# A change to a kernel

A Trainium2 kernel in Tile for eight cores. Each change is traced through the code before it is run; then its result is given, and at the end why.

## The inputs

From the reference program:

~~~python
D_MODEL = 1024
BATCH = 1
SEQ = 512
DEPTH = 2
HGRN_HEADS = 4
HGRN_DK = D_MODEL // (2 * HGRN_HEADS)
HGRN_DV = D_MODEL // (2 * HGRN_HEADS)
RET_HEADS = 4
RET_DK = D_MODEL // (2 * RET_HEADS)
RET_DV = D_MODEL // (2 * RET_HEADS)
LIN_CHUNK = 64
EVEN_COLS = [HGRN_HEADS * HGRN_DK, HGRN_HEADS * HGRN_DK, HGRN_HEADS * HGRN_DV, HGRN_HEADS * HGRN_DV,
             RET_HEADS * RET_DK, RET_HEADS * RET_DK, RET_HEADS * RET_DV, RET_HEADS * RET_DV]
EVEN_MIX_OUT = HGRN_HEADS * HGRN_DV + RET_HEADS * RET_DV
NSA_HD = 64
NSA_HEADS = D_MODEL // NSA_HD
NSA_KV_GROUPS = 2
CMP_BLOCK = 32
CMP_STRIDE = 16
SLC_BLOCK = 64
SLC_TOPN = 16
WINDOW = 512
Q_BLOCK = 128
KVW = NSA_KV_GROUPS * NSA_HD
ODD_COLS = [NSA_HEADS * NSA_HD, KVW, KVW, KVW, KVW, KVW, KVW, 3 * NSA_HEADS]
FFN_HIDDEN = ((8 * D_MODEL // 3 + 255) // 256) * 256
N_EVEN = (DEPTH + 1) // 2
N_ODD = DEPTH // 2
RMS_EPS = 1e-6
NEG_INF = -1e30
FORCE_SCORE = 1e9
kernel_name = "hgrn2_retention_nsa_hybrid"
def setup_float32(seed: int = 0) -> dict:
    key = jax.random.key(0)
    ks = jax.random.split(key, 20)
    f32 = jnp.float32
    w = lambda k, shape, fan_in: jax.random.normal(k, shape, f32) * (fan_in ** -0.5)
    gain = lambda k, shape: 1.0 + 0.02 * jax.random.normal(k, shape, f32)
    even_in = sum(EVEN_COLS)
    odd_in = sum(ODD_COLS)
    return {
        'x': jax.random.normal(ks[0], (BATCH, SEQ, D_MODEL), f32),
        'mix_norm': gain(ks[1], (DEPTH, D_MODEL)),
        'ffn_norm': gain(ks[2], (DEPTH, D_MODEL)),
        'final_norm': gain(ks[3], (D_MODEL,)),
        'even_w_in': w(ks[4], (N_EVEN, D_MODEL, even_in), D_MODEL),
        'hgrn_lower_bounds': 0.1 * jax.random.normal(ks[5], (N_EVEN + 1, HGRN_HEADS * HGRN_DK), f32),
        'hgrn_out_norm': gain(ks[6], (N_EVEN, HGRN_DV)),
        'ret_out_norm': gain(ks[7], (N_EVEN, RET_DV)),
        'even_w_out': w(ks[8], (N_EVEN, EVEN_MIX_OUT, D_MODEL), EVEN_MIX_OUT),
        'odd_w_in': w(ks[9], (N_ODD, D_MODEL, odd_in), D_MODEL),
        'cmp_pos_k': 0.1 * jax.random.normal(ks[10], (N_ODD, CMP_BLOCK, NSA_HD), f32),
        'cmp_pos_v': 0.1 * jax.random.normal(ks[11], (N_ODD, CMP_BLOCK, NSA_HD), f32),
        'cmp_w1_k': w(ks[12], (N_ODD, CMP_BLOCK * NSA_HD, NSA_HD), CMP_BLOCK * NSA_HD),
        'cmp_w2_k': w(ks[13], (N_ODD, NSA_HD, NSA_HD), NSA_HD),
        'cmp_w1_v': w(ks[14], (N_ODD, CMP_BLOCK * NSA_HD, NSA_HD), CMP_BLOCK * NSA_HD),
        'cmp_w2_v': w(ks[15], (N_ODD, NSA_HD, NSA_HD), NSA_HD),
        'odd_w_out': w(ks[16], (N_ODD, NSA_HEADS * NSA_HD, D_MODEL), NSA_HEADS * NSA_HD),
        'ffn_w_gate_up': w(ks[17], (DEPTH, D_MODEL, 2 * FFN_HIDDEN), D_MODEL),
        'ffn_w_down': w(ks[18], (DEPTH, FFN_HIDDEN, D_MODEL), FFN_HIDDEN),
    }
def setup_float32(seed=0):
    import zlib
    import numpy as np
    out = dict(_drawn_inputs(seed))
    spreads = {}
    factors = {'ffn_norm': 2.953,
     'final_norm': 9.016,
     'hgrn_lower_bounds': 8.0,
     'hgrn_out_norm': 6.027,
     'ret_out_norm': 6.029,
     'cmp_pos_k': 64.0,
     'cmp_pos_v': 8.0,
     'cmp_w1_k': 7.149,
     'cmp_w2_k': 7.677}
    for name, (base, spread) in spreads.items():
        noise = np.random.default_rng([zlib.crc32(name.encode()), seed]).standard_normal(out[name].shape)
        drawn = base * np.exp(spread * noise) if base else spread * noise
        out[name] = __import__('jax').numpy.asarray(drawn.astype(out[name].dtype))
    for name, factor in factors.items():
        out[name] = (out[name] * factor).astype(out[name].dtype)
    return out
def setup_inputs():
    return {k: jnp.asarray(v).astype(jnp.bfloat16) for k, v in setup_float32(0).items()}
~~~

## The kernel

This version passes the check below. Parts that the changes do not touch are left out, as marked.

~~~python
import numpy as np
import ml_dtypes
from concourse import bass, mybir
BF = mybir.dt.bfloat16
F32 = mybir.dt.float32
U8 = mybir.dt.uint8
ACT = mybir.ActivationFunctionType
ALU = mybir.AluOpType
AX = mybir.AxisListType
G = [list(range(8))]
NEG = -1e30
EPS = 1e-6
def input_shard_spec():
    return {
        "even_w_in": (None, None, "core_a"),
        "ffn_w_down": (None, ("core_a", "core_b", "hbm"), None),
    }
def bf16(a):
    return np.asarray(a, dtype=np.float32).astype(ml_dtypes.bfloat16)
def const_arrays():
    idx = np.arange(128)
    c = {}
# ... lines 23 to 83 left out
def kernel(tc, ins, outs):
    nc = tc.nc
    V, S, P, T, Y = nc.vector, nc.scalar, nc.gpsimd, nc.tensor, nc.sync
# ... lines 87 to 90 left out
    ) as rp, tc.psum_pool(name="ps", bufs=4) as pp:
        def sb(shape, dt, name, tag=None):
            return ap.tile(shape, dt, name=name, tag=tag or name)
        def wt(shape, dt, name):
            return wp.tile(shape, dt, name=name, tag=name)
        def tmp(shape, dt, tag, bufs=2):
            return rp.tile(shape, dt, name=tag, tag=tag, bufs=bufs)
        def ps(shape, dt=F32, tag="a"):
            return pp.tile(shape, dt, name="ps_" + tag, tag=tag)
        def dep(x, y):
            tc.add_manual_dep(
                x.ins, y.ins.name,
                mybir.DependencyInfo(mybir.DependencyClass.NoSync, mybir.DependencyReason.DATA), reason="order",
            )
        LE = "natural_log_exp_and_others"
        x_t = [sb([128, 1024], BF, "x_t%d" % i, "yr%d" % i if i < 3 else "res") for i in range(4)]
        xv = ins["x"][0].rearrange("(i p) d -> p i d", p=128)
        ident = wt([128, 128], BF, "ident")
# ... lines 109 to 123 left out
        def load_win(e, j):
            e.dma_start(
                out=win[:, j],
                in_=ins["even_w_in"][0, :, bass.ds(head * 128 + j * 512, 128)].rearrange("(k p) c -> p k c", p=128),
            )
# ... lines 129 to 148 left out
        def hold(src, *dsts):
            for d in dsts:
                V.tensor_copy(d, src[0:1, 0:1])
        def hold_ffn(src, gu, dn):
            hold(src, gu[0:1, 0, 0, 0:1], gu[0:1, 1, 0, 0:1], dn[0:1, 0, 0:1], dn[0:1, 2, 0:1])
        def load_ffn(l, after=None):
            gu = wt([128, 2, 8, 352], BF, f"gu{l}")
            dn = wt([128, 3, 1024], BF, f"dn{l}")
            if after is not None:
                hold_ffn(after, gu, dn)
            for j in range(2):
                Y.dma_start(
                    out=gu[:, j],
                    in_=ins["ffn_w_gate_up"][l, :, bass.ds(pid * 352 + j * 2816, 352)].rearrange(
                        "(k p) c -> p k c", p=128
                    ),
                )
            Y.dma_start(out=dn[:, 0:2], in_=ins["ffn_w_down"][l, 0:256, :].rearrange("(k p) c -> p k c", p=128))
            Y.dma_start(out=dn[0:96, 2], in_=ins["ffn_w_down"][l, 256:352, :])
            return gu, dn
        gu0, dn0 = load_ffn(0)
        wq = wt([128, 8, 128], BF, "wq")
        wcc = wt([128, 8, 128], BF, "wcc")
# ... lines 172 to 175 left out
        w2 = wt([128, 64], BF, "w2")
        pos = wt([32, 128], BF, "pos")
        caus = wt([128, 2, 128], BF, "caus")
        cmc = wt([128, 4, 31], BF, "cmc")
# ... lines 180 to 190 left out
        V.memset(epsc[:], EPS)
        def warm(n, rhs=None):
            rhs = wrm[:] if rhs is None else rhs
            p = ps([128, rhs.shape[-1]], F32, "b")
            for _ in range(n):
                T.matmul(p[:], ones[:, 0:128], rhs, start=True, stop=True)
# ... lines 197 to 199 left out
        V.memset(ATd[:], 0.0)
        ATo = sb([128, 2, 256], BF, "ATo")
        ATs = sb([128, 2, 128], BF, "ATs")
        m32 = sb([128, 4, 32], BF, "m32")
# ... lines 204 to 208 left out
        gix = [0, 18, 8, 26, 34]
        xnTh = [sb([128, 2, 512], BF, "xnT%d" % z, "hn%d" % z) for z in range(4)]
        xr = lambda k: xnTh[k // 2][:, k % 2]
        kq = sb([128, 2, 512], BF, "kq")
# ... lines 213 to 217 left out
        on = sb([128, 2], F32, "on")
        RP = 1024 * EPS
# ... lines 220 to 222 left out
        V.memset(epsx[:], RP)
        def sumsq(e, i, c0, c1, o):
            junk = tmp([128, 1024], BF, "junk")
            if e is S:
                S.activation(junk[:, c0:c1], x_t[i][:, c0:c1], ACT.Square, accum_out=ssx[:, o : o + 1])
            else:
                e.scalar_tensor_tensor(
                    junk[:, c0:c1], x_t[i][:, c0:c1], 1.0, x_t[i][:, c0:c1], ALU.mult, ALU.mult,
                    accum_out=ssx[:, o : o + 1],
                )
        def rstd_x(i):
            r, q = rsx[:, i : i + 1], ssx[:, i : i + 1]
            if i in (0, 2):
                if i:
                    P.tensor_scalar(r, q, ssx[:, 4:5], RP, ALU.add, ALU.add)
                else:
                    P.tensor_scalar(r, q, RP, None, ALU.add)
                P.tensor_tensor(r, r, mhalf[:, 0:1], ALU.pow)
            else:
                S.activation(r, q, ACT.Ln, bias=epsx[:])
                S.activation(r, r, ACT.Exp, scale=-0.5)
        def scale_x(i):
            V.tensor_scalar(xs[i][:], x_t[i][:], rsx[:, i : i + 1], 32.0, ALU.mult, ALU.mult)
        def xpose(z, k):
            zs = slice(z * 256, z * 256 + 256)
            pt = ps([128, 256], BF, "b" if k % 3 else "a")
            for i in range(2):
                T.transpose(pt[:, i * 128 : (i + 1) * 128], xs[2 * z + i][:, k * 128 : (k + 1) * 128], ident[:])
            if k > (5 if z else 2):
                S.activation(xr(k)[:, zs], pt[:], ACT.Copy, scale=gmf[:, k : k + 1])
            else:
                V.tensor_scalar(xr(k)[:, zs], pt[:], gmf[:, k : k + 1], None, ALU.mult)
        def clamp(o, p):
            V.tensor_scalar(o, p, -44.0, None, ALU.max)
        def sigm3(o, step, scale=1.0):
            if step == 1:
                S.activation(o, o, ACT.Ln, bias=1.0, scale=scale)
            else:
                S.activation(o, o, ACT.Exp, scale=-1.0)
        def projT(w, j0, j1, tag, rhs, kt=8):
            p = ps([j1 - j0, 512], F32, tag)
            for k in range(kt):
                T.matmul(p[:], w(k)[:, j0:j1], rhs(k), start=(k == 0), stop=(k == kt - 1))
            return p
        hz = [slice(0, 256), slice(256, 512)]
        sq = sb([128, 512], F32, "sq")
        sg = sb([128, 512], F32, "sg")
        sgn = sb([128, 512], F32, "sgn")
        hlT = sb([128, 4, 128], BF, "hlT")
        vt = sb([128, 4, 128], BF, "vt")
        qc = sb([128, 512], F32, "qc", "gqc")
        E = mybir.EngineType
        with tc.manual_schedule(engines={E.PE, E.DVE, E.Activation, E.Pool}):
            warm(10)
            sumsq(V, 0, 0, 1024, 0)
            sumsq(S, 1, 0, 1024, 1)
# ... lines 279 to 284 left out
            pgm = ps([128, 18], BF, "b")
            T.transpose(pgm[:], gmrA[:], ident[0:18, 0:18])
            V.tensor_copy(gmf[:, 0:18], pgm[:])
            sumsq(S, 3, 0, 1024, 3)
# ... lines 289 to 301 left out
            for t in range(3):
                sigm3(lbf[:, 0:1], t)
            for k in range(8):
                xpose(1, k)
                if k == 5:
                    V.tensor_scalar(lbf[:, 1:2], lbf[:, 0:1], -1.0, 1.0, ALU.mult, ALU.add)
                    V.tensor_tensor(e1[:, 3:4], lbf[:, 1:2], flags[:, 0:1], ALU.mult)
                    V.tensor_scalar(e1[:, 2:3], e1[:, 3:4], -1.0, None, ALU.mult)
                    V.scalar_tensor_tensor(e1[:, 4:5], lbf[:, 0:1], flags[:, 0:1], flags[:, 3:4], ALU.mult, ALU.add)
            def l_xpose(z):
                zs = slice(2 * z, 2 * z + 2)
                plt = ps([128, 2, 128], BF, "a")
                for i in range(2):
                    T.transpose(plt[:, i], Lf[:, (2 * z + i) * 128 : (2 * z + i + 1) * 128], ident[:])
                V.tensor_copy(hlT[:, zs], plt[:])
            def half_proj(z, p, j):
                for k in range(8):
                    T.matmul(p[:], win[:, j, k], xr(k)[:, hz[z]], start=(k == 0), stop=(k == 7))
            def v_proj(i):
                for k in range(8):
                    T.matmul(pv[:, i], xr(k)[:, i * 128 : (i + 1) * 128], win[:, 2, k], start=(k == 0), stop=(k == 7))
            def g_proj(k0, k1):
                for k in range(k0, k1):
                    T.matmul(pg[:], win[:, 3, k], xr(k), start=(k == 0), stop=(k == 7))
            pd, ex, xl, pa = {}, {}, {}, {}
            def lev_pe(n):
                pd[n] = ps([128, 4, 128], F32, "a")
                for i in range(4):
                    rhs = []
                    if n < 7:
                        rhs = [(i, n)]
                    elif n == 7:
                        rhs = [(i, 8 if i % 2 == 0 else 7)]
                    else:
                        rhs = [[(0, 8), (1, 9)], [(1, 8)], [(2, 7)], [(3, 7), (2, 9)]][i]
                    for z, (a, b) in enumerate(rhs):
                        T.matmul(pd[n][:, i], hlT[:, a], lev[:, b], start=(z == 0), stop=(z == len(rhs) - 1))
            def lev_exp(n):
                ex[n] = tmp([128, 512], BF, "ex", bufs=4)
                S.activation(ex[n][:], pd[n][:].rearrange("p i t -> p (i t)"), ACT.Exp)
            def lev_mul(n):
                xl[n] = tmp([128, 512], BF, "xl", bufs=4)
                for h in range(2):
                    sl = lambda t: t.rearrange("p (b h m) -> p b h m", h=2, m=1 << n)[:, :, h]
                    (V if h or n in VK else P).tensor_tensor(sl(xl[n][:]), sl(ex[n][:]), sl(kq[:, h]), ALU.mult)
# ... lines 347 to 381 left out
            def mm_ev(n):
                p = pa[n]
                if n == 8:
                    S.copy(ATo[:], p[:])
                elif n == 7:
                    V.tensor_copy(ATs[:], p[:])
# ... lines 388 to 394 left out
            VK = (6, 7, 4)
            kt1 = [tmp([128, 256], F32, "f1k") for z in range(2)]
            pq = [ps([128, 256], F32, "b") for z in range(2)]
            for j, p, dst in ((1, pf, sf), (0, pq, qc)):
# ... lines 399 to 401 left out
            pgm = ps([128, 26], BF, "b")
            T.transpose(pgm[:], gmrB[:], ident[0:26, 0:26])
            V.tensor_copy(gmf[:, 18:44], pgm[:])
            V.tensor_scalar(on[:, 0:1], gmf[:, 42:43], flags[:, 0:1], None, ALU.mult)
            V.scalar_tensor_tensor(on[:, 1:2], gmf[:, 43:44], flags[:, 1:2], on[:, 0:1], ALU.mult, ALU.add)
            pv = ps([128, 4, 128], F32, "b")
            h0, h1_ = hz
            gs = flags[:, 0:1]
            def lf(z):
                S.activation(Lf[:, hz[z]], sf[:, hz[z]], ACT.Ln, scale=e1[:, 3:4], bias=e1[:, 4:5])
                P.tensor_scalar(kt1[z][:], sf[:, hz[z]], e1[:, 2:3], e1[:, 3:4], ALU.mult, ALU.add)
            def sq_step(z, t):
                if t == 0:
                    S.activation(sq[:, hz[z]], qc[:, hz[z]], ACT.Exp, scale=-1.0)
                else:
                    sigm3(sq[:, hz[z]], t, gs)
            def kq0(z):
                V.scalar_tensor_tensor(kq[:, 0, hz[z]], pf[z][:], flags[:, 2:3], kt1[z][:], ALU.mult, ALU.add)
            def kq1(z):
                V.tensor_tensor(kq[:, 1, hz[z]], qc[:, hz[z]], sq[:, hz[z]], ALU.mult)
            sigm3(sf[:, h0], 0)
            sigm3(sf[:, h0], 1)
            sigm3(sf[:, h1_], 0)
            sigm3(sf[:, h0], 2)
            sigm3(sf[:, h1_], 1)
            lf(0)
            sigm3(sf[:, h1_], 2)
            sq_step(0, 0)
            lf(1)
# ... lines 431 to 446 left out
            LV = [8, 7, 5, 4, 3, 2, 1, 0, 6]
# ... lines 448 to 452 left out
            for n in LV[:3]:
                lev_exp(n)
            S.copy(vt[:], pv[:])
            lev_exp(4)
            lev_mul(8)
            mm_ev("d")
            def sg_step(t):
                if t == 0:
                    S.activation(sg[:], gc[:], ACT.Exp, scale=-1.0)
                else:
                    sigm3(sg[:], t)
            gk = 2
            for t in range(1, 10):
# ... lines 466 to 476 left out
                if t == 5:
                    po = [ps([128, 256], F32, "a") for z in range(2)]
                    T.matmul(po[0][:, 128:256], vt[:, 0], ATs[:, 0], start=True, stop=False)
                    T.matmul(po[1][:], vt[:, 0], ATo[:, 0], start=True, stop=False)
                    T.matmul(po[1][:], vt[:, 1], ATo[:, 1], start=False, stop=False)
                    T.matmul(po[1][:, 128:256], vt[:, 2], ATs[:, 1], start=False, stop=False)
                if t == 5:
# ... lines 484 to 487 left out
                if t in (6, 7):
                    warm(1, wrm[:, 0:256])
                if t == 8:
                    for g in range(4):
                        (V.tensor_copy if g % 2 else S.copy)(
                            ATd[32 * g : 32 * g + 32, :, 32 * g : 32 * g + 32], m32[32 * g : 32 * g + 32]
                        )
            for z in range(2):
                ktop = (P if z else V).tensor_tensor(sgn[:, hz[z]], gc[:, hz[z]], sg[:, hz[z]], ALU.mult)
            osend = sb([128, 8, 64], BF, "osend")
            osf = osend[:].rearrange("p s t -> p (s t)")
            osq = tmp([128, 512], BF, "b1k", bufs=4)
            ou = tmp([128, 512], F32, "f2k", bufs=4)
            rs = tmp([128, 512], F32, "f2k", bufs=4)
            pss = []
            for z in range(2):
# ... lines 504 to 506 left out
                S.activation(osq[:, zs], po[z][:], ACT.Square)
                V.scalar_tensor_tensor(ou[:, zs], po[z][:], on[:, 1:2], sgn[:, zs], ALU.mult, ALU.mult)
            for z in range(2):
                zs = hz[z]
# ... lines 511 to 513 left out
            for z in range(2):
                zs = hz[z]
                S.activation(rs[:, zs], rs[:, zs], ACT.Exp, scale=-0.5)
                V.tensor_tensor(osf[:, zs], ou[:, zs], rs[:, zs], ALU.mult)
        def finish(pieces, gi, name, table, defer=True):
            q = tmp([128, 8, 64], BF, "b1k", bufs=4)
            hs = [sb([128, 2, 64], BF if defer else F32, name + "_hs%d" % z, ("hs%d" if defer else "hsf%d") % z) for z in range(4)]
            pss = ps([128, 64], F32, "b")
            pj = []
            for j in range(4):
                p = pieces(j)
                pj.append(p)
                g0 = gix[gi] + 2 * j
                hl = V.tensor_tensor(
                    hs[j][:], p[:], gmf[:, g0 : g0 + 2].unsqueeze(2).to_broadcast([128, 2, 64]), ALU.mult
                )
                a = S.activation(q[:, 2 * j : 2 * j + 2], p[:], ACT.Square)
            if gi == 4:
                return q, hs
            for k in range(8):
                T.matmul(pss[:], ones[:], q[:, k], start=(k == 0), stop=(k == 7))
            warm(NW[gi], q[:].rearrange("p k t -> p (k t)"))
            r = tmp([128, 64], F32, "nr")
            a = S.activation(r[:], pss[:], ACT.Ln, bias=epsc[:], scale=1.0 / 1024)
            if table is not None:
                dep(a, table)
            last = S.activation(r[:], r[:], ACT.Exp, scale=-0.5)
            if not defer:
                hf = hs
                hs = [sb([128, 2, 64], BF, name + "_hb%d" % z, "hs%d" % z) for z in range(4)]
                for z in range(4):
                    V.tensor_tensor(hs[z][:], hf[z][:], r[:].unsqueeze(1).to_broadcast([128, 2, 64]), ALU.mult)
                r = None
            hn, rr = gather(hs, r, name)
            res = sb([128, 2, 8, 64], BF, name + "_res", "res")
            for j in range(4):
                js = slice(2 * j, 2 * j + 2)
                dep(V.tensor_copy(res[:, 0, js], pj[j][:]), hl)
                V.tensor_tensor(res[:, 1, js], pj[j][:], res[:, 0, js], ALU.subtract)
            return res, hn, rr, last
        NW = {1: 0, 2: 0, 3: 0}
        def gather(hs, r, name):
            hn = [sb([128, 2, 512], BF, name + "_%d" % z, "hn%d" % z) for z in range(4)]
            rr = None if r is None else sb([128, 512], F32, name + "_rr", "sf")
            so = [t[:] for t in hn] + ([] if r is None else [rr[:]])
            with tc.collective(replica_groups=G, shared_outs=so, sems=len(so)) as cc:
                incs = [
                    cc.remote_dma_broadcast_einops(
                        hn[z][:], hs[z][:], remote_sem=cc.sems[z], repeat="R p k t -> S p k (R t)"
                    )
                    for z in range(4)
                ]
                if r is not None:
                    incs.append(
                        cc.remote_dma_broadcast_einops(rr[:], r[:], remote_sem=cc.sems[4], repeat="R p t -> S p (R t)")
                    )
                for z in range(len(so)):
                    cc.wait_inc(cc.sems[z], incs[z], acquire=[so[z]])
            return (lambda k: hn[k // 2][:, k % 2]), rr
        def residual(j, res, after=None):
            p = ps([128, 2, 64], F32, "a")
            for i in range(2):
                m_ = T.matmul(
                    p[:].rearrange("p n t -> p (n t)"), ident[:], res[:, i, 2 * j : 2 * j + 2].rearrange("p n t -> p (n t)"),
                    start=(i == 0), stop=False,
                )
                if after is not None:
                    dep(m_, after)
            return p
        def outproj(osend, wo, name, res):
            rc = sb([128, 8, 64], BF, name + "_rc", "rc")
            with tc.collective(replica_groups=G, shared_outs=[rc[:]], sems=1) as cc:
                inc = cc.remote_dma_broadcast_einops(rc[:], osend[:], remote_sem=cc.sems[0], rearrange="R p S t -> S p R t")
                cc.wait_inc(cc.sems[0], inc, acquire=[rc[:]])
            pre = []
            for j in range(4):
                if res is not xo:
                    pre.append(residual(j, res))
                    continue
                p = ps([128, 2, 64], F32, "a")
                for i in range(2):
                    n = 2 * j + i
                    T.matmul(p[:, i], res[:, n * 128 : (n + 1) * 128], ident[0:64, 0:64], start=(i == 0), stop=False)
                pre.append(p)
            def pieces(j):
                p = pre[j]
                for n in (2 * j, 2 * j + 1):
                    for k in range(8):
                        T.matmul(
                            p[:, n % 2], wo[:, k, n * 128 : (n + 1) * 128], rc[:, k],
                            start=False, stop=(k == 7 and n % 2 == 1),
                        )
                return p
            return pieces
        def ffn(hn, rr, gu, dn, name, after, res):
            act = sb([128, 3, 512], BF, name + "_act", "act")
            pre = S.preload_act_table(ACT.Silu)
            dep(pre, after)
            gp = [ps([min(128, 352 - m * 128), 512], F32, "a") for m in range(3)]
            up = [ps([min(128, 352 - m * 128), 512], F32, "b") for m in range(3)]
            for k0, k1 in ((0, 2), (2, 4), (4, 8)):
                for m in range(3):
                    c0, c1 = m * 128, min(352, m * 128 + 128)
                    for j, pp_ in ((0, gp), (1, up)):
                        for k in range(k0, k1):
                            T.matmul(pp_[m][:], gu[:, j, k, c0:c1], hn(k), start=(k == 0), stop=(k == 7))
            for m in range(3):
                n = min(128, 352 - m * 128)
                s = tmp([128, 512], F32, "sig_s")
                u = tmp([128, 512], F32, "f2k", bufs=4)
                V.tensor_tensor(s[:n], gp[m][:], rr[:n], ALU.mult)
                a = S.activation(s[:n], s[:n], ACT.Silu)
                dep(a, pre)
                V.tensor_tensor(u[:n], up[m][:], rr[:n], ALU.mult)
                V.tensor_tensor(act[:n, m], u[:n], s[:n], ALU.mult)
            le = S.preload_act_table_set(LE)
            dep(le, a)
            PC = ((0, 2), (2, 4), (4, 6), (6, 7), (7, 8))
            where = {n: (j, n - a_) for j, (a_, b_) in enumerate(PC) for n in range(a_, b_)}
# ... lines 633 to 636 left out
            def down(n, m):
                if n not in pn:
                    pn[n] = ps([128, 8, 64], F32, "a" if n % 2 else "b")
                T.matmul(pn[n][:], dn[: kk[m], m, n * 128 : (n + 1) * 128], act[: kk[m], m], start=(m == 0), stop=(m == 2))
                if m == 2:
                    j, i = where[n]
                    if n % 2:
                        V.tensor_copy(ys[j][:, :, i], pn[n][:])
                    else:
                        S.copy(ys[j][:, :, i], pn[n][:])
            for n in range(4):
                down(n, 0)
                down(n, 1)
            for n in range(4):
                down(n, 2)
            for n in range(4, 7):
                for m in range(3):
                    down(n, m)
            for h in range(2):
                p = ps([128, 4, 64], F32, "ba"[h])
                for m in range(3):
                    T.matmul(
                        p[:], dn[: kk[m], m, 896:1024], act[: kk[m], m, 256 * h : 256 * h + 256],
                        start=(m == 0), stop=(m == 2),
                    )
                (V.tensor_copy if h else S.copy)(ys[4][:, 4 * h : 4 * h + 4, 0], p[:])
            with tc.collective(replica_groups=G, shared_outs=[t[:] for t in yr], sems=5) as cc:
                incs = [
                    cc.remote_dma_broadcast_einops(
                        yr[j][:], ys[j][:], remote_sem=cc.sems[j], rearrange="R p S n t -> S p R n t"
                    )
                    for j in range(5)
                ]
                for j in range(5):
                    cc.wait_inc(cc.sems[j], incs[j], acquire=[yr[j][:]])
            prev = [None]
            def pieces(j):
                p = residual(j, res, prev[0])
                for i in range(1 if j < 3 else 2):
                    o = p[:] if j < 3 else p[:, i]
                    y = yr[j + i]
                    for r in range(8):
                        prev[0] = T.matmul(
                            o, ident[:], y[:, r] if j < 3 else y[:, r, 0], start=False, stop=(r == 7 and (j < 3 or i == 1))
                        )
                return p
            return pieces, le
        def emit_out(q, hs, table):
            fs = [sb([128, 256], BF, "fs%d" % z) for z in range(2)]
            frt = wp.tile([128, 2, 8, 352], BF, name="frt", tag="gu0")
# ... lines 687 to 689 left out
            for z in range(2):
                for h in range(2):
                    for w in range(2):
                        T.transpose(pt[z][h * 64 : h * 64 + 64, w], hs[2 * h + z][:, w], ident[:])
            for h in range(2):
                for k in range(8):
                    T.matmul(pc[h * 64 : h * 64 + 64], q[:, k], ones[:, 0:1], start=(k == 0), stop=(k == 7))
            r = tmp([128, 1], F32, "nrc")
            a = S.activation(r[:], pc[:], ACT.Ln, bias=epsc[:], scale=1.0 / 1024)
            dep(a, table)
            S.activation(r[:], r[:], ACT.Exp, scale=-0.5)
            for z in range(2):
                pf_ = pt[z][:].rearrange("p a b -> p (a b)")
                if z:
                    V.tensor_scalar(fs[z][:], pf_, r[:], None, ALU.mult)
                else:
                    S.activation(fs[z][:], pf_, ACT.Copy, scale=r[:])
# ... lines 707 to 717 left out
        op0 = outproj(osend, wo0, "o0", xo)
        warm(5, osq[:])
        h1, hn, rr, last = finish(op0, 1, "n1", None)
        hold(hn(0), w1[0:1, 0, 0:1], w1[64:65, 0, 64:65], w2[0:1, 0:1], w2[64:65, 0:1])
        hold(hn(0), wcc[0:1, 0, 0:1], wcc[0:1, 0, 64:65], wk[0:1, 0, 0:1], wk[0:1, 0, 64:65], wq[0:1, 0, 0:1])
        hold(hn(0), wv[0:1, 0, 0:1], wv[0:1, 0, 64:65], wv[0:1, 0, 128:129])
        def ocols(dst, off, n):
            Y.dma_start(out=dst, in_=ow[:, bass.ds(off, n)].rearrange("(k p) c -> p k c", p=128))
        ocols(wcc[:, :, 0:64], grp * 64 + 1024, 64)
        ocols(wcc[:, :, 64:128], grp * 64 + 1152, 64)
        ocols(wk[:, :, 0:64], grp * 64 + 1280, 64)
        ocols(wk[:, :, 64:128], grp * 64 + 1536, 64)
        ocols(wq[:], pid * 128, 128)
        ocols(wv[:, :, 0:64], grp * 64 + 1408, 64)
        ocols(wv[:, :, 64:128], grp * 64 + 1664, 64)
        ocols(wv[:, :, 128:134], pid * 6 + 1792, 6)
        Y.dma_start(out=w1[0:64, :, 0:64], in_=ins["cmp_w1_k"][0].rearrange("(l d) h -> d l h", d=64))
        Y.dma_start(out=w1[64:128, :, 64:128], in_=ins["cmp_w1_v"][0].rearrange("(l d) h -> d l h", d=64))
        Y.dma_start(out=w2[0:64], in_=ins["cmp_w2_k"][0])
        Y.dma_start(out=w2[64:128], in_=ins["cmp_w2_v"][0])
        Y.dma_start(out=pos[:, 0:64], in_=ins["cmp_pos_k"][0])
        Y.dma_start(out=pos[:, 64:128], in_=ins["cmp_pos_v"][0])
        Y.dma_start(out=caus[:], in_=c["caus"][:])
        Y.dma_start(out=cmc[:], in_=c["cmc"][:])
        Y.dma_start(out=cmct[:], in_=c["cmct"][:])
        Y.dma_start(out=valid[:], in_=c["valid"][:])
        Y.dma_start(out=qa[64:70], in_=c["qaug"][bass.ds(pid, 1)].rearrange("o p h t -> p (o h) t"))
        Y.dma_start(out=kas[64:70], in_=c["kaug"][:])
        Y.dma_start(out=kaw[64:70], in_=c["kaug"][:])
        Y.dma_start(out=kca[64:70], in_=c["kcaug"][:])
        pieces, le = ffn(hn, rr, gu0, dn0, "f0", last, h1)
        h2, hn, rr, last = finish(pieces, 2, "n2", le)
        wo1 = wt([128, 8, 1024], BF, "wo1")
        hold(hn(0), wo1[0:1, 0, 0:1])
        Y.dma_start(out=wo1[:], in_=ins["odd_w_out"][0].rearrange("(k p) c -> p k c", p=128))
        gu1, dn1 = load_ffn(1, hn(0))
        ptp = ps([128, 32], BF, "b")
        T.transpose(ptp[:], pos[:], ident[0:32, 0:32])
        posT = sb([128, 32], BF, "posT")
        V.tensor_copy(posT[:], ptp[:])
        pb = ps([128, 1], F32, "b")
        for l in range(32):
            T.matmul(pb[:], w1[:, l], posT[:, l : l + 1], start=(l == 0), stop=(l == 31))
        posb = sb([128, 2], F32, "posb")
        V.tensor_copy(posb[:, 0:1], pb[:])
        rhl = sb([1, 2, 512], BF, "rhl")
        rcol = sb([128, 4], F32, "rcol")
        kvc = sb([128, 512], BF, "kvc")
        vs = sb([128, 4, 65], BF, "vs")
        vw = sb([128, 4, 65], BF, "vw")
        dep(P.memset(vs[:], 1.0), ktop)
        dep(P.memset(vw[:], 1.0), ktop)
        vca = sb([31, 65], BF, "vca")
        dep(P.memset(vca[:], 1.0), ktop)
        gates = sb([128, 4, 6], F32, "gates")
        xh = sb([128, 2, 31], F32, "xh")
        hid = sb([128, 31], BF, "hid")
        oacc = sb([128, 2, 4, 64], F32, "oacc")
        oo = sb([128, 4, 128], BF, "oo")
        K = 70
        units = [(0, "s"), (0, "w"), (1, "s"), (1, "w")]
        NU = len(units)
        sc, mx, pr, tp, pT, pov = {}, {}, {}, {}, {}, {}
        blk = [0, 1, 3, 6]
        def a_pe(u):
            hd, br = units[u]
            ka = kas if br == "s" else kaw
            t02 = ps([128, 512], F32, "a")
            t1 = ps([128, 256], F32, "b")
            t3 = ps([128, 512], F32, "a")
            sc[u] = [t02[:, 384:512], t1[:], t02[:, 0:384], t3[:]]
            for i in range(4):
                n = (i + 1) * 128
                T.matmul(sc[u][i], qa[:K, hd, i * 128 : n], ka[:K, 0:n], start=True, stop=False)
                T.matmul(sc[u][i][:, i * 128 : n], ident[:], caus[:, 0], start=False, stop=True)
        def a_red(u):
            mx[u] = tmp([128, 4], F32, "mneg", bufs=3)
            for i in range(4):
                V.tensor_reduce(mx[u][:, i : i + 1], sc[u][i], AX.X, ALU.max, negate=True)
        def a_exp(u):
            pr[u] = tmp([128, 10, 128], BF, "pr")
            for i in range(4):
                S.activation(
                    pr[u][:, blk[i] : blk[i] + i + 1], sc[u][i].rearrange("p (b k) -> p b k", k=128), ACT.Exp,
                    bias=mx[u][:, i : i + 1],
                )
        def b_pe(u):
            tp[u] = [ps([128, 6, 128], BF, "b"), ps([128, 4, 128], BF, "b")]
            for i in range(4):
                for k in range(i + 1):
                    T.transpose(tp[u][i // 3][:, blk[i] + k if i < 3 else k], pr[u][:, blk[i] + k], ident[:])
        def b_ev(u):
            pT[u] = tmp([128, 10, 128], BF, "pT")
            (S.copy if u else V.tensor_copy)(pT[u][:, 0:6], tp[u][0][:])
            V.tensor_copy(pT[u][:, 6:10], tp[u][1][:])
        def c_pe(u):
            po = pov[u] = ps([128, 4, 65], F32, "b")
            va = vs if units[u][1] == "s" else vw
            for i in range(4):
                for kt in range(i + 1):
                    T.matmul(po[:, i], pT[u][:, blk[i] + kt], va[:, kt], start=(kt == 0), stop=(kt == i))
        def weigh(o, po, gi):
            rec = tmp([128, 4], F32, "rec")
            V.reciprocal(rec[:], po[:, :, 64])
            V.tensor_tensor(rec[:], rec[:], gates[:, :, gi], ALU.mult)
            V.tensor_tensor(o, po[:, :, 0:64], rec[:].unsqueeze(2).to_broadcast([128, 4, 64]), ALU.mult)
        def c_tail(u):
            weigh(oacc[:, units[u][0]], pov[u], units[u][0] * 3 + 1)
        def x_pe():
            sc["c"] = ps([128, 8, 32], F32, "b")
            for j in range(8):
                o = sc["c"][:, j, 0:31]
                i = j % 4
                T.matmul(o, qa[:K, j // 4, i * 128 : (i + 1) * 128], kca[:K], start=True, stop=False)
                T.matmul(o, ident[:], cmc[:, i], start=False, stop=True)
        def x_red():
            m = tmp([128, 8], F32, "mnegc", bufs=1)
            V.tensor_reduce(m[:], sc["c"][:, :, 0:31], AX.X, ALU.max, negate=True)
            pr["c0"] = tmp([128, 8, 31], F32, "pc", bufs=1)
            V.tensor_tensor(pr["c0"][:], sc["c"][:, :, 0:31], m[:].unsqueeze(2).to_broadcast([128, 8, 31]), ALU.add)
        def x_exp():
            pr["c"] = tmp([128, 8, 31], BF, "pce", bufs=1)
            S.activation(pr["c"][:], pr["c0"][:], ACT.Exp)
        def xb_pe():
            for hd in range(2):
                tp["c%d" % hd] = ps([31, 4, 128], BF, "b")
                for i in range(4):
                    T.transpose(tp["c%d" % hd][:, i], pr["c"][:, hd * 4 + i], ident[:])
        def xb_ev():
            pT["c"] = tmp([31, 8, 128], BF, "pTc", bufs=1)
            S.copy(pT["c"][:, 0:4], tp["c0"][:])
            V.tensor_copy(pT["c"][:, 4:8], tp["c1"][:])
        def xc_pe():
            for hd in range(2):
                po = pov["c%d" % hd] = ps([128, 4, 65], F32, "b")
                for i in range(4):
                    T.matmul(po[:, i], pT["c"][:, hd * 4 + i], vca[:], start=True, stop=True)
        def v_part(j):
            pv = ps([128, 2, 134], F32, "b")
            for i in range(2):
                for k in range(8):
                    t0 = 128 * (2 * j + i)
                    T.matmul(pv[:, i], hn(k)[:, t0 : t0 + 128], wv[:, k], start=(k == 0), stop=(k == 7))
            return pv
        def v_ev(j, pv):
            for i in range(2):
                r_ = rcol[:, 2 * j + i : 2 * j + i + 1]
                S.activation(vw[:, 2 * j + i, 0:64], pv[:, i, 64:128], ACT.Copy, scale=r_)
            V.tensor_tensor(
                vs[:, 2 * j : 2 * j + 2, 0:64], pv[:, :, 0:64],
                rcol[:, 2 * j : 2 * j + 2].unsqueeze(2).to_broadcast([128, 2, 64]), ALU.mult,
            )
            gj = gates[:, 2 * j : 2 * j + 2]
            V.tensor_tensor(gj, pv[:, :, 128:134], rcol[:, 2 * j : 2 * j + 2].unsqueeze(2).to_broadcast([128, 2, 6]), ALU.mult)
            clamp(gj, gj)
        with tc.manual_schedule(engines={E.PE, E.DVE, E.Activation}):
            pk = ps([128, 512], F32, "a")
            pq = ps([128, 512], F32, "a")
            for half in range(2):
                for p, w in ((pk, wk), (pq, wq)):
                    for k in range(4 * half, 4 * half + 4):
                        T.matmul(p[:], w[:, k], hn(k), start=(k == 0), stop=(k == 7))
            fk = tmp([128, 512], F32, "f2k", bufs=4)
            fq = tmp([128, 512], F32, "f2k", bufs=4)
            V.tensor_tensor(kas[0:64], pk[0:64], rr[0:64], ALU.mult)
            S.copy(fk[64:128], pk[64:128])
            V.scalar_tensor_tensor(qa[0:64, 0], pq[0:64], 0.125, rr[0:64], ALU.mult, ALU.mult)
            S.mul(fq[64:128], pq[64:128], 0.125)
            P.tensor_tensor(kaw[0:64], fk[64:128], rr[64:128], ALU.mult)
            P.tensor_tensor(qa[0:64, 1], fq[64:128], rr[64:128], ALU.mult)
            P.tensor_copy(rhl[:, 0], rr[0:1])
            P.tensor_tensor(rhl[:, 1], rr[0:1], rhl[:, 0], ALU.subtract)
            pc = ps([128, 512], F32, "b")
            def c_proj(k0, k1):
                for k in range(k0, k1):
                    T.matmul(pc[:], wcc[:, k], hn(k), start=(k == 0), stop=(k == 7))
            c_proj(0, 4)
            a_pe(0)
            a_red(0)
            a_exp(0)
            c_proj(4, 8)
            a_pe(1)
            V.tensor_tensor(kvc[:], pc[:], rr[:], ALU.mult)
            a_red(1)
            a_exp(1)
            b_pe(0)
            b_ev(0)
            ph = ps([128, 31], F32, "b")
            for l in range(32):
                T.matmul(ph[:], w1[:, l], kvc[:, bass.ds(l, 31, step=16)], start=(l == 0), stop=(l == 31))
            V.tensor_scalar(xh[:, 0], ph[:], posb[:, 0:1], None, ALU.add)
            clamp(xh[:, 1], xh[:, 0])
            b_pe(1)
            b_ev(1)
            a_pe(2)
            a_red(2)
            for t in range(3):
                sigm3(xh[:, 1], t)
            prc = ps([128, 4], F32, "b")
            for i in range(4):
                for z in range(2):
                    T.matmul(
                        prc[:, i : i + 1], rhl[:, z, i * 128 : (i + 1) * 128], ones[0:1, 0:1], start=(z == 0), stop=(z == 1)
                    )
            S.copy(rcol[:], prc[:])
            a_exp(2)
            pv0 = v_part(0)
            V.tensor_tensor(hid[:], xh[:, 0], xh[:, 1], ALU.mult)
            v_ev(0, pv0)
            pkv = ps([64, 2, 64], F32, "b")
            T.matmul(pkv[0:64, 0, 0:31], w2[0:64], hid[0:64], start=True, stop=True)
            T.matmul(pkv[0:31, 1], hid[64:128], w2[64:128], start=True, stop=True)
            S.copy(kca[0:64], pkv[0:64, 0, 0:31])
            S.copy(vca[:, 0:64], pkv[0:31, 1])
            a_pe(3)
            a_red(3)
            pv1 = v_part(1)
            a_exp(3)
            v_ev(1, pv1)
            for t in range(3):
                sigm3(gates[:], t)
            b_pe(2)
            b_ev(2)
            x_pe()
            c_pe(0)
            x_red()
            x_exp()
            c_tail(0)
            c_pe(1)
            om0 = tmp([128, 4, 64], F32, "f1k")
            weigh(om0[:], pov[1], 2)
            P.tensor_tensor(oacc[:, 0], oacc[:, 0], om0[:], ALU.add)
            V.tensor_tensor(
                gates[:].rearrange("p i (h b) -> p i h b", b=3)[:, :, :, 0],
                gates[:].rearrange("p i (h b) -> p i h b", b=3)[:, :, :, 0],
                valid[:].unsqueeze(2).to_broadcast([128, 4, 2]), ALU.mult,
            )
            b_pe(3)
            b_ev(3)
            xb_pe()
            xb_ev()
            c_pe(2)
            c_tail(2)
            xc_pe()
            rc2 = tmp([128, 2, 4], F32, "rc2", bufs=1)
            for hd in range(2):
                V.reciprocal(rc2[:, hd], pov["c%d" % hd][:, :, 64])
            for hd in range(2):
                V.tensor_tensor(rc2[:, hd], rc2[:, hd], gates[:, :, hd * 3], ALU.mult)
            oms = [tmp([128, 4, 64], F32, "f2k", bufs=4) for hd in range(2)]
            for hd in range(2):
                V.tensor_tensor(
                    oms[hd][:], pov["c%d" % hd][:, :, 0:64], rc2[:, hd].unsqueeze(2).to_broadcast([128, 4, 64]), ALU.mult
                )
            P.tensor_tensor(oacc[:, 1], oacc[:, 1], oms[1][:], ALU.add)
            V.tensor_tensor(oo[:, :, 0:64], oacc[:, 0], oms[0][:], ALU.add)
            c_pe(3)
            warm(3, pT[3][:, 6:10].rearrange("p b k -> p (b k)"))
            om1 = tmp([128, 4, 64], F32, "f2k", bufs=4)
            weigh(om1[:], pov[3], 5)
            V.tensor_tensor(oo[:, :, 64:128], oacc[:, 1], om1[:], ALU.add)
        pt = ps([128, 4, 128], BF, "b")
        for i in range(4):
            T.transpose(pt[:, i], oo[:, i], ident[:])
        osend2 = sb([128, 8, 64], BF, "osend2")
        warm(2, oo[:].rearrange("p i t -> p (i t)"))
        V.tensor_copy(osend2[:].rearrange("p s t -> p (s t)"), pt[:].rearrange("p i t -> p (i t)"))
        h3, hn, rr, last = finish(outproj(osend2, wo1, "o1", h2), 3, "n3", None)
        pieces, le = ffn(hn, rr, gu1, dn1, "f1", last, h3)
        q, hs = finish(pieces, 4, "n4", le)
        emit_out(q, hs, le)
~~~

## The check

Each version is built for the chip and then run in the instruction-level simulator with its race detector on. The run must end, and the outputs must be finite and agree with the reference within bounds. A version can fail by a data race, a semaphore race, a deadlock, NaN or inf, wrong values, a read of memory that it has not written, or a refusal by the build. The simulator fills memory that was never written with NaN and refuses most reads of bytes that still belong to an earlier tile. Tile gives a tile its slot at its first write; tiles of one tag take their slots in the order in which the code first writes them, while other ready work may be reordered; a deadlock over slots is found when the kernel is built. The race detector takes semaphore waits and drains, with what follows from them, as order. Queue order serves between TensorE's matmuls and transposes, except in the row-tile case below; on another engine it does not order a compute instruction's write after an earlier compute instruction's read, whatever the distance. It also counts as data races, when nothing orders them, two engines on one PSUM bank and 32-partition quadrant, reads included; two matmuls from different row tiles of one tiling mode into one bank and quadrant; and two Pool instructions in which different Q7 cores both read or both write the same 16 partitions, the cores being counted from each operand's start partition. A wait on an engine's compute instruction covers its earlier compute instructions. Most reads of SBUF or PSUM bytes last written under another tensor's name are refused, padding included.

## Change 1, to the kernel above

~~~diff
--- before.py
+++ after.py
@@ -605,7 +605,7 @@
                         )
                 return p
             return pieces
-        def ffn(hn, rr, gu, dn, name, after, res):
+        def ffn(hn, rr, gu, dn, name, after, res, mid=None):
             act = sb([128, 3, 512], BF, name + "_act", "act")
             pre = S.preload_act_table(ACT.Silu)
             dep(pre, after)
@@ -660,6 +660,8 @@
                         start=(m == 0), stop=(m == 2),
                     )
                 (V.tensor_copy if h else S.copy)(ys[4][:, 4 * h : 4 * h + 4, 0], p[:])
+            if mid is not None:
+                mid()
             with tc.collective(replica_groups=G, shared_outs=[t[:] for t in yr], sems=5) as cc:
                 incs = [
                     cc.remote_dma_broadcast_einops(
@@ -745,24 +747,25 @@
         Y.dma_start(out=kas[64:70], in_=c["kaug"][:])
         Y.dma_start(out=kaw[64:70], in_=c["kaug"][:])
         Y.dma_start(out=kca[64:70], in_=c["kcaug"][:])
-        pieces, le = ffn(hn, rr, gu0, dn0, "f0", last, h1)
+        posT = sb([128, 32], BF, "posT")
+        def pos_t():
+            ptp = ps([128, 32], BF, "b")
+            T.transpose(ptp[:], pos[:], ident[0:32, 0:32])
+            V.tensor_copy(posT[:], ptp[:])
+        pieces, le = ffn(hn, rr, gu0, dn0, "f0", last, h1, pos_t)
         h2, hn, rr, last = finish(pieces, 2, "n2", le)
         wo1 = wt([128, 8, 1024], BF, "wo1")
         hold(hn(0), wo1[0:1, 0, 0:1])
         Y.dma_start(out=wo1[:], in_=ins["odd_w_out"][0].rearrange("(k p) c -> p k c", p=128))
         gu1, dn1 = load_ffn(1, hn(0))
-        ptp = ps([128, 32], BF, "b")
-        T.transpose(ptp[:], pos[:], ident[0:32, 0:32])
-        posT = sb([128, 32], BF, "posT")
-        V.tensor_copy(posT[:], ptp[:])
         pb = ps([128, 1], F32, "b")
         for l in range(32):
             T.matmul(pb[:], w1[:, l], posT[:, l : l + 1], start=(l == 0), stop=(l == 31))
         posb = sb([128, 2], F32, "posb")
         V.tensor_copy(posb[:, 0:1], pb[:])
-        rhl = sb([1, 2, 512], BF, "rhl")
+        rhl = sb([1, 2, 512], BF, "rhl", "sgn")
         rcol = sb([128, 4], F32, "rcol")
-        kvc = sb([128, 512], BF, "kvc")
+        kvc = sb([128, 512], BF, "kvc", "ATo")
         vs = sb([128, 4, 65], BF, "vs")
         vw = sb([128, 4, 65], BF, "vw")
         dep(P.memset(vs[:], 1.0), ktop)
@@ -782,10 +785,10 @@
         def a_pe(u):
             hd, br = units[u]
             ka = kas if br == "s" else kaw
-            t02 = ps([128, 512], F32, "a")
-            t1 = ps([128, 256], F32, "b")
+            t01 = ps([128, 384], F32, "b")
+            t2 = ps([128, 384], F32, "a")
             t3 = ps([128, 512], F32, "a")
-            sc[u] = [t02[:, 384:512], t1[:], t02[:, 0:384], t3[:]]
+            sc[u] = [t01[:, 0:128], t01[:, 128:384], t2[:], t3[:]]
             for i in range(4):
                 n = (i + 1) * 128
                 T.matmul(sc[u][i], qa[:K, hd, i * 128 : n], ka[:K, 0:n], start=True, stop=False)
@@ -807,7 +810,7 @@
                 for k in range(i + 1):
                     T.transpose(tp[u][i // 3][:, blk[i] + k if i < 3 else k], pr[u][:, blk[i] + k], ident[:])
         def b_ev(u):
-            pT[u] = tmp([128, 10, 128], BF, "pT")
+            pT[u] = tmp([128, 10, 128], BF, "pT", bufs=3)
             (S.copy if u else V.tensor_copy)(pT[u][:, 0:6], tp[u][0][:])
             V.tensor_copy(pT[u][:, 6:10], tp[u][1][:])
         def c_pe(u):
@@ -846,7 +849,7 @@
         def xb_ev():
             pT["c"] = tmp([31, 8, 128], BF, "pTc", bufs=1)
             S.copy(pT["c"][:, 0:4], tp["c0"][:])
-            V.tensor_copy(pT["c"][:, 4:8], tp["c1"][:])
+            S.copy(pT["c"][:, 4:8], tp["c1"][:])
         def xc_pe():
             for hd in range(2):
                 po = pov["c%d" % hd] = ps([128, 4, 65], F32, "b")
@@ -907,12 +910,12 @@
                 T.matmul(ph[:], w1[:, l], kvc[:, bass.ds(l, 31, step=16)], start=(l == 0), stop=(l == 31))
             V.tensor_scalar(xh[:, 0], ph[:], posb[:, 0:1], None, ALU.add)
             clamp(xh[:, 1], xh[:, 0])
+            a_pe(2)
+            for t in range(3):
+                sigm3(xh[:, 1], t)
+            a_red(2)
             b_pe(1)
             b_ev(1)
-            a_pe(2)
-            a_red(2)
-            for t in range(3):
-                sigm3(xh[:, 1], t)
             prc = ps([128, 4], F32, "b")
             for i in range(4):
                 for z in range(2):
@@ -924,20 +927,20 @@
             pv0 = v_part(0)
             V.tensor_tensor(hid[:], xh[:, 0], xh[:, 1], ALU.mult)
             v_ev(0, pv0)
+            pv1 = v_part(1)
+            v_ev(1, pv1)
+            a_pe(3)
+            a_red(3)
             pkv = ps([64, 2, 64], F32, "b")
             T.matmul(pkv[0:64, 0, 0:31], w2[0:64], hid[0:64], start=True, stop=True)
             T.matmul(pkv[0:31, 1], hid[64:128], w2[64:128], start=True, stop=True)
             S.copy(kca[0:64], pkv[0:64, 0, 0:31])
             S.copy(vca[:, 0:64], pkv[0:31, 1])
-            a_pe(3)
-            a_red(3)
-            pv1 = v_part(1)
+            b_pe(2)
+            b_ev(2)
             a_exp(3)
-            v_ev(1, pv1)
             for t in range(3):
                 sigm3(gates[:], t)
-            b_pe(2)
-            b_ev(2)
             x_pe()
             c_pe(0)
             x_red()
@@ -972,7 +975,7 @@
             P.tensor_tensor(oacc[:, 1], oacc[:, 1], oms[1][:], ALU.add)
             V.tensor_tensor(oo[:, :, 0:64], oacc[:, 0], oms[0][:], ALU.add)
             c_pe(3)
-            warm(3, pT[3][:, 6:10].rearrange("p b k -> p (b k)"))
+            warm(6, pT[3][:, 6:10].rearrange("p b k -> p (b k)"))
             om1 = tmp([128, 4, 64], F32, "f2k", bufs=4)
             weigh(om1[:], pov[3], 5)
             V.tensor_tensor(oo[:, :, 64:128], oacc[:, 1], om1[:], ALU.add)
@@ -980,7 +983,7 @@
         for i in range(4):
             T.transpose(pt[:, i], oo[:, i], ident[:])
         osend2 = sb([128, 8, 64], BF, "osend2")
-        warm(2, oo[:].rearrange("p i t -> p (i t)"))
+        warm(4, oo[:].rearrange("p i t -> p (i t)"))
         V.tensor_copy(osend2[:].rearrange("p s t -> p (s t)"), pt[:].rearrange("p i t -> p (i t)"))
         h3, hn, rr, last = finish(outproj(osend2, wo1, "o1", h2), 3, "n3", None)
         pieces, le = ffn(hn, rr, gu1, dn1, "f1", last, h3)
~~~

### Trace

1. Hunks in order.
 - `ffn` gains `mid=None` and calls `mid()` after the last `ys[4]` evacuation, before the collective.
 - `ptp`, its transpose and the copy into `posT` move into `pos_t`, passed only to f0. It uses one PSUM tile of tag "b".
 - `rhl` takes tag "sgn" and `kvc` takes tag "ATo".
 - `a_pe` now uses `t01` (tag "b", 384 fp32), `t2` (tag "a", 384) and `t3` (tag "a", 512).
 - `pT` gets three buffers.
 - `xb_ev` evacuates both halves on ScalarE.
 - `a_pe(2)`, the `xh` sigmoid and `a_red(2)` precede `b_pe(1)`. `v_part(1)`/`v_ev(1)` and `a_pe(3)`/`a_red(3)` precede `pkv`. `b_pe(2)`/`b_ev(2)` precede `a_exp(3)`.
 - `warm(3)` becomes 6 and `warm(2)` becomes 4.

2. Does `pos_t` read `pos` before it is written? `Y.dma_start(out=pos[:, 0:64]...)` and the `64:128` load both stand before the call of `ffn`, and together they cover [32,128]. The transpose takes [32,128] to [128,32] against `ident[0:32, 0:32]`, the shapes unchanged. `posT` is fully written by `V.tensor_copy(posT[:], ptp[:])` and is read later by the `pb` loop. The preceding `hold` calls wait on `hn(0)`, gathered before `ffn`, so no printed wait leads from the `pos` load to f0's own collective. The cycle suspected there does not exist in the printed lines.

3. Can `ptp` lack a bank? Before `mid()`, the last "b" tile is `p` of h=0, read by `S.copy`. Every `pn[n]` is evacuated inside `down` at m == 2: n=0..3 in the second loop, n=4..6 in the third. All older "b" tiles therefore have their last access earlier in the code. `ptp` ends with its V copy, before `pss` of `finish`. The call in f1 passes nothing, so `mid` is None there.

4. Tag "sgn": are bytes or accesses still alive? `sgn` is 512 × 4 = 2048 bytes per partition; `rhl` is 2 × 512 × 2 = 2048. The last printed read of `sgn` is `V.scalar_tensor_tensor(ou[:, zs], po[z][:], on[:, 1:2], sgn[:, zs], ...)`, long before `P.tensor_copy(rhl[:, 0], rr[0:1])`. The slot release makes that Pool write wait for V's reads, and those reads waited for Pool's earlier write of half 1. Both halves `rhl[:, 0]` and `rhl[:, 1]` are written over the full 512 columns before `prc` reads `rhl[:, z, i * 128 : (i + 1) * 128]`, so no stale bytes are read under the new name.

5. Tag "ATo": `ATo` is 2 × 256 × 2 = 1024 bytes, `kvc` 512 × 2 = 1024. `ATo` is read by the `po[1]` matmuls at t == 5. `kvc` is written whole by `V.tensor_tensor(kvc[:], pc[:], rr[:], ALU.mult)`. Its reads `bass.ds(l, 31, step=16)` reach 0 + 480 for l=0, 16 + 480 = 496 for l=16 and 31 + 480 = 511 for l=31, inside the tile. Whether left-out lines use either tag again cannot be seen.

6. Space: `pT` adds 10 × 128 × 2 = 2560 bytes. The shared tags return 2048 + 1024 = 3072. Net is −512 bytes per partition; `posT` only moves.

7. Does the new packing of `t01` break accumulation? 384 × 4 = 1536 bytes fit one 2 KiB bank. Order for i=0: start=True into 0:128, then `ident`/`caus` start=False into 0:128. For i=1: start=True into 128:384 clears the whole bank's bits. The Trainium skill's PSUM page says such a clear touches bits, not data. Group 0 already has its last addition, and nothing is added to columns 0:128 afterwards. The i=1 mask then lands on `sc[1][:, 128:256]`, tile columns 256:384, whose bits that group set. i=2 and i=3 have banks of their own: `sc[2][:, 256:384]` and `sc[3][:, 384:512]`.

8. Do V and ScalarE meet in bank `t01`? `a_exp` for i=0 needs only `mx[u][:, 0:1]`, while V may be reducing columns 128:384 for i=1. By data alone this would be a collision. Tile, however, orders any two engines on one bank within a tensor, so the i=0 exponential follows both reduces of `t01` in code order. PE writes precede the reduces in the same way. No race follows.

9. Tag "b" and "a" occupancy in code order (4 slots each), looking for a tile whose release lies after the first write that needs its slot.
 - `pk`, `pq`: a=2, read before `a_pe(0)`.
 - `pc`: b=1. `a_pe(0)`: b=2, a=2, released by `a_exp(0)`.
 - `a_pe(1)`: b=2, a=2. `kvc` frees `pc`; `a_exp(1)` frees the rest.
 - `b_pe(0)`: b=2, freed. `ph`: b=1, freed by `xh[:, 0]`.
 - `a_pe(2)`: b=1, a=2. `b_pe(1)`: b=3, back to 1. `prc`: b=2. `rcol` and `a_exp(2)` bring b=0, a=0.
 - `pv0`: b=1, freed. `pv1`: b=1, freed.
 - `a_pe(3)`: b=1, a=2. `pkv`: b=2, back to 1. `b_pe(2)`: b=3, back to 1. `a_exp(3)`: 0.
 - `x_pe` and `c_pe(0)`: b=2; later code follows the old sequence.
 The peak is 3, so following code order on every engine always finds a slot.

10. SBUF rotations. `pr` has 2: `pr[2]` needs `b_pe(0)`, `pr[3]` needs `b_pe(1)`; both are earlier. `pT` is now 3: `pT[2]` is written before `c_pe(0)` while 0 and 1 live, and takes the third. `pT[3]` needs `pT[0]`, read by `c_pe(0)`, which precedes `b_ev(3)`. `mneg` has 3: `mx[3]` needs `a_exp(0)`. With two `pT` buffers the order would still have been legal, so the third carries no risk.

11. Values across the moves. `v_ev(1)` needs `rcol`, written by `S.copy(rcol[:], prc[:])` above. `sigm3(gates[:], t)` follows both `clamp(gj, gj)` calls. `hid` is formed after three `sigm3` steps on `xh[:, 1]` and before `pkv`. `kca` and `vca` are written before `x_pe` and `xc_pe`. `b_pe(2)` reads `pr[2]` from `a_exp(2)`. Every producer remains above its consumer.

12. Engine and tile-position legality. ScalarE may read PSUM and write bf16 SBUF, so `S.copy(pT["c"][:, 4:8], tp["c1"][:])` is legal and covers 31 partitions of both. The `pkv` pair from rows 0:64 and 64:128 is unchanged: its outputs have 64 and 31 partitions, hence different column widths and not one tiling mode. Nothing new writes its bank between them. The prior user of the bank that `pkv` reuses has been read by another engine, whose wait orders the new PE write.

13. Extra `warm` matmuls: `pT[3][:, 6:10]` is 4 × 128 = 512 columns, one bank; `oo` also gives 512. Both sources are written before. Each start=True overwrites a private tile that nobody reads.

14. Weighing: no printed line yields a fault. The riskiest new access is the `t01` bank, shared by i=0 and i=1 between PE, V and ScalarE. It is closed by the finished i=0 group, `T.matmul(sc[u][i][:, i * 128 : n], ident[:], caus[:, 0], start=False, stop=True)`, together with Tile's bank ordering. Remaining doubt lies in left-out tag uses. The forecast is a pass.

Verdict before the run: it passes the check (chance of passing: 91 in 100).

### Result

The version passed the check.

## Why change 1 passed

A near version deadlocked:

~~~text
concourse.bass_interp.DeadlockException: Deadlock detected!
Tile pT_1453 (needed by I-1454, InstTensorCopy from kernel.py::814) is waiting for a slot of tag 'pT' (without tag= or offset=, a tile's tag is its name) of pool 'r' (bufs=2); all of that tag's slots are held by pT_1288, pT_1357.
Tile ps_b_1481 (needed by I-1482, InstMatmult from kernel.py::821) is waiting for a slot of tag 'b' of pool 'ps' (bufs=4); all of that tag's slots are held by ps_b_1420, ps_b_1441, ps_b_1442, ps_b_1464.
Tile ps_a_1632 (needed by I-1633, InstMatmult from kernel.py::576) is waiting for a slot of tag 'a' of pool 'ps' (bufs=4); all of that tag's slots are held by ps_a_1421, ps_a_1422, ps_a_1626, ps_a_1629.
[cut]
~~~

From that version to this one:

~~~diff
--- before.py
+++ after.py
@@ -764,7 +764,7 @@
         posb = sb([128, 2], F32, "posb")
         V.tensor_copy(posb[:, 0:1], pb[:])
-        rhl = sb([1, 2, 512], BF, "rhl")
+        rhl = sb([1, 2, 512], BF, "rhl", "sgn")
         rcol = sb([128, 4], F32, "rcol")
-        kvc = sb([128, 512], BF, "kvc")
+        kvc = sb([128, 512], BF, "kvc", "ATo")
         vs = sb([128, 4, 65], BF, "vs")
         vw = sb([128, 4, 65], BF, "vw")
@@ -811,5 +811,5 @@
                     T.transpose(tp[u][i // 3][:, blk[i] + k if i < 3 else k], pr[u][:, blk[i] + k], ident[:])
         def b_ev(u):
-            pT[u] = tmp([128, 10, 128], BF, "pT")
+            pT[u] = tmp([128, 10, 128], BF, "pT", bufs=3)
             (S.copy if u else V.tensor_copy)(pT[u][:, 0:6], tp[u][0][:])
             V.tensor_copy(pT[u][:, 6:10], tp[u][1][:])
~~~

The weak place is `b_ev(2)`. It writes `pT[2]` before `c_pe(0)` has read `pT[0]`, and the change moves `a_exp(3)` behind it on ScalarE. The line that keeps this right is `pT[u] = tmp([128, 10, 128], BF, "pT", bufs=3)`: `pT[2]` takes a third slot.

The near version had two slots. In its message `pT_1453`, likely `pT[2]`, waits while `pT_1288` and `pT_1357` hold both. `pT[0]` is released only by `c_pe(0)`, whose `po` is likely `ps_b_1481`. The four "b" slots are likely held by `t01` of `a_pe(3)` (1420), the `tp[2]` pair (1441, 1442) and `sc["c"]` (1464). The pair waits for `b_ev(2)`, `t01` for `a_exp(3)` queued behind it, and `sc["c"]` for `x_red` behind V's part. That closes the cycle; the "a" line follows, since 1421 and 1422, likely `t2` and `t3`, also wait for `a_exp(3)`.

The kernel before the change also had two `pT` slots and `b_ev(2)` before `c_pe(0)`. There `a_exp(3)` preceded `b_ev(2)`, so `t1` was free and `po` got the fourth "b" slot.

That a slot is given at the first write comes from the check's text, and the message shows the slots still held. Tile releases a slot only after the tile's last access. The tags "sgn" and "ATo" only save space.

On a chip. No chip run of this version is shown, and a pass in the simulator leaves that open.

The trace in hindsight. Step 9 reached the right outcome, since its counts (peak of three "b" tiles) hold once `pT[2]` has a slot. Step 10 saw that "`pT[2]` is written before `c_pe(0)` while 0 and 1 live, and takes the third", which is the real reason.

Step 10 is false where it says "With two `pT` buffers the order would still have been legal". With two, `b_ev(2)` blocks, and 1 (`t01`) + 2 (`tp[2]`) + 1 (`sc["c"]`) = 4 "b" tiles leave no slot for `po`; the near version deadlocked.

Steps 5 and 14 left open the unseen uses of "sgn" and "ATo"; the pass settles them for the simulator. Step 12 guessed at the tiling modes of the unchanged `pkv` pair.

To carry over. When a change reorders stages that share rotating buffers, ask for each tile written before an older one's last reader whether that reader can still get its own PSUM slot, counting the tiles whose readers are now queued behind the blocked write.
